# Startup loads of norm gains, attention sinks and forget-gate bias moved between queues and to later points, with the sink reordering moved into the unit loop

A Trainium2 kernel in raw Bass, reviewed for correctness before it was run.

## The reference

~~~python
import math
import jax, jax.numpy as jnp
from jax import lax
import numpy as np
D_MODEL = 2048
BATCH = 1
SEQ = 256
DEPTH = 2
N_MIXERS = 2
HEAD_DIM = 64
N_HEADS = D_MODEL // HEAD_DIM
SWA_KV_HEADS = 8
SWA_GROUP = N_HEADS // SWA_KV_HEADS
WINDOW = 128
BLOCK = 128
ROPE_THETA = 500000.0
ROT_DIM = HEAD_DIM // 4
D_FF = int(math.ceil((8 * D_MODEL / 3) / 256) * 256)
N_SWA = (DEPTH + 1) // 2
N_FOX = DEPTH // 2
RMS_EPS = 1e-6
kernel_name = "hybrid_swa_sink_fox_swiglu_sandwich"
def rmsnorm(x, g):
    x32 = x.astype(jnp.float32)
    y = x32 * lax.rsqrt(jnp.mean(x32 * x32, axis=-1, keepdims=True) + RMS_EPS) * g.astype(jnp.float32)
    return y.astype(x.dtype)
def rotary_tables(positions, dtype):
    inv_freq = ROPE_THETA ** (-jnp.arange(0, ROT_DIM, 2, dtype=jnp.float32) / ROT_DIM)
    ang = positions.astype(jnp.float32)[..., None] * inv_freq
    return jnp.cos(ang)[:, :, None, :].astype(dtype), jnp.sin(ang)[:, :, None, :].astype(dtype)
def partial_rotary(x, cos, sin):
    xr, xp = x[..., :ROT_DIM], x[..., ROT_DIM:]
    x1, x2 = xr[..., :ROT_DIM // 2], xr[..., ROT_DIM // 2:]
    rot = jnp.concatenate([x1 * cos - x2 * sin, x2 * cos + x1 * sin], axis=-1)
    return jnp.concatenate([rot, xp], axis=-1)
def swa_sink_attention(h, w_in, sinks, w_out, cos, sin):
    B, S, _ = h.shape
    nblk = S // BLOCK
    qkv = h @ w_in
    qd, kd = N_HEADS * HEAD_DIM, SWA_KV_HEADS * HEAD_DIM
    q = qkv[..., :qd].reshape(B, S, N_HEADS, HEAD_DIM)
    k = qkv[..., qd:qd + kd].reshape(B, S, SWA_KV_HEADS, HEAD_DIM)
    v = qkv[..., qd + kd:].reshape(B, S, SWA_KV_HEADS, HEAD_DIM)
    q = partial_rotary(q, cos, sin)
    k = partial_rotary(k, cos, sin)
    qb = q.reshape(B, nblk, BLOCK, SWA_KV_HEADS, SWA_GROUP, HEAD_DIM)
    def band(t):
        tb = t.reshape(B, nblk, BLOCK, SWA_KV_HEADS, HEAD_DIM)
        prev = jnp.pad(tb[:, :-1], ((0, 0), (1, 0), (0, 0), (0, 0), (0, 0)))
        return jnp.concatenate([prev, tb], axis=2)
    kband, vband = band(k), band(v)
    scale = HEAD_DIM ** -0.5
    s = jnp.einsum('bnqkgd,bnskd->bnkgqs', qb, kband).astype(jnp.float32) * scale
    q_loc = jnp.arange(BLOCK)[:, None]
    s_loc = jnp.arange(2 * BLOCK)[None, :]
    rel = BLOCK + q_loc - s_loc
    in_win = (rel >= 0) & (rel < WINDOW)
    has_prev = (jnp.arange(nblk) > 0)[:, None, None] | (s_loc >= BLOCK)[None]
    valid = (in_win[None] & has_prev)[None, :, None, None]
    s = jnp.where(valid, s, -jnp.inf)
    sink = sinks.astype(jnp.float32).reshape(SWA_KV_HEADS, SWA_GROUP)[None, None, :, :, None, None]
    m = jnp.maximum(jnp.max(s, axis=-1, keepdims=True), sink)
    p = jnp.exp(s - m)
    denom = jnp.sum(p, axis=-1, keepdims=True) + jnp.exp(sink - m)
    probs = (p / denom).astype(v.dtype)
    out = jnp.einsum('bnkgqs,bnskd->bnqkgd', probs, vband).reshape(B, S, N_HEADS * HEAD_DIM)
    return out @ w_out
def forgetting_attention(h, w_in, b_f, w_out):
    B, S, _ = h.shape
    nblk = S // BLOCK
    hd = N_HEADS * HEAD_DIM
    proj = h @ w_in
    q = proj[..., :hd].reshape(B, S, N_HEADS, HEAD_DIM)
    k = proj[..., hd:2 * hd].reshape(B, S, N_HEADS, HEAD_DIM)
    v = proj[..., 2 * hd:3 * hd].reshape(B, S, N_HEADS, HEAD_DIM)
    f_logit = proj[..., 3 * hd:]
    log_f = jax.nn.log_sigmoid(f_logit.astype(jnp.float32) + b_f.astype(jnp.float32))
    c = jnp.transpose(jnp.cumsum(log_f, axis=1), (0, 2, 1))
    key_pos = jnp.arange(S)
    scale = HEAD_DIM ** -0.5
    def block(i):
        start = i * BLOCK
        qi = lax.dynamic_slice_in_dim(q, start, BLOCK, axis=1)
        ci = lax.dynamic_slice_in_dim(c, start, BLOCK, axis=2)
        s = jnp.einsum('bqhd,bshd->bhqs', qi, k).astype(jnp.float32) * scale
        s = s + ci[..., :, None] - c[:, :, None, :]
        t_pos = start + jnp.arange(BLOCK)
        s = jnp.where(key_pos[None, :] <= t_pos[:, None], s, -jnp.inf)
        p = jax.nn.softmax(s, axis=-1).astype(v.dtype)
        return jnp.einsum('bhqs,bshd->bqhd', p, v)
    out = lax.map(block, jnp.arange(nblk))
    out = jnp.transpose(out, (1, 0, 2, 3, 4)).reshape(B, S, hd)
    return out @ w_out
def swiglu_ffn(h, w_gate_up, w_down):
    gu = h @ w_gate_up
    gate, up = gu[..., :D_FF], gu[..., D_FF:]
    return (jax.nn.silu(gate) * up) @ w_down
def setup_inputs(seed: int = 0) -> dict:
    key = jax.random.key(seed)
    ks = jax.random.split(key, 10)
    f32 = jnp.float32
    x = jax.random.normal(ks[0], (BATCH, SEQ, D_MODEL), f32)
    positions = jnp.broadcast_to(jnp.arange(SEQ, dtype=jnp.int32), (BATCH, SEQ)).astype(jnp.int32)
    norm_gains = 1.0 + 0.05 * jax.random.normal(ks[1], (DEPTH, 4, D_MODEL), f32)
    swa_in_dim = (N_HEADS + 2 * SWA_KV_HEADS) * HEAD_DIM
    swa_w_in = jax.random.normal(ks[2], (N_SWA, D_MODEL, swa_in_dim), f32) * D_MODEL ** -0.5
    swa_sinks = 0.5 * jax.random.normal(ks[3], (N_SWA, N_HEADS), f32)
    swa_w_out = jax.random.normal(ks[4], (N_SWA, N_HEADS * HEAD_DIM, D_MODEL), f32) * (N_HEADS * HEAD_DIM) ** -0.5
    fox_in_dim = 3 * N_HEADS * HEAD_DIM + N_HEADS
    fox_w_in = jax.random.normal(ks[5], (N_FOX, D_MODEL, fox_in_dim), f32) * D_MODEL ** -0.5
    fox_b_f = 2.0 + 0.5 * jax.random.normal(ks[6], (N_FOX, N_HEADS), f32)
    fox_w_out = jax.random.normal(ks[7], (N_FOX, N_HEADS * HEAD_DIM, D_MODEL), f32) * (N_HEADS * HEAD_DIM) ** -0.5
    ffn_w_gate_up = jax.random.normal(ks[8], (DEPTH, D_MODEL, 2 * D_FF), f32) * D_MODEL ** -0.5
    ffn_w_down = jax.random.normal(ks[9], (DEPTH, D_FF, D_MODEL), f32) * D_FF ** -0.5
    return {"x": x, "positions": positions, "norm_gains": norm_gains,
            "swa_w_in": swa_w_in, "swa_sinks": swa_sinks, "swa_w_out": swa_w_out,
            "fox_w_in": fox_w_in, "fox_b_f": fox_b_f, "fox_w_out": fox_w_out,
            "ffn_w_gate_up": ffn_w_gate_up, "ffn_w_down": ffn_w_down}
def reference(x, positions, norm_gains, swa_w_in, swa_sinks, swa_w_out,
              fox_w_in, fox_b_f, fox_w_out, ffn_w_gate_up, ffn_w_down):
    cos, sin = rotary_tables(positions, x.dtype)
    for i in range(DEPTH):
        g = norm_gains[i]
        h = rmsnorm(x, g[0])
        if i % N_MIXERS == 0:
            j = i // N_MIXERS
            y = swa_sink_attention(h, swa_w_in[j], swa_sinks[j], swa_w_out[j], cos, sin)
        else:
            j = i // N_MIXERS
            y = forgetting_attention(h, fox_w_in[j], fox_b_f[j], fox_w_out[j])
        x = x + rmsnorm(y, g[1])
        h = rmsnorm(x, g[2])
        y = swiglu_ffn(h, ffn_w_gate_up[i], ffn_w_down[i])
        x = x + rmsnorm(y, g[3])
    return x
_drawn_inputs = setup_inputs
def setup_inputs(seed=0):
    import zlib
    import numpy as np
    out = dict(_drawn_inputs(seed))
    spreads = {}
    factors = {}
    for name, (base, spread) in spreads.items():
        noise = np.random.default_rng([zlib.crc32(name.encode()), seed]).standard_normal(out[name].shape)
        drawn = base * np.exp(spread * noise) if base else spread * noise
        out[name] = __import__('jax').numpy.asarray(drawn.astype(out[name].dtype))
    for name, factor in factors.items():
        out[name] = (out[name] * factor).astype(out[name].dtype)
    return out
~~~

## The kernel before

This version passed the check below.

Parts that the change does not touch are left out, as marked.

~~~python
from contextlib import ExitStack
import concourse.bass as bass
import numpy as np
from concourse import mybir
from concourse.alu_op_type import AluOpType as ALU
F32 = mybir.dt.float32
F32R = mybir.dt.float32r
I32 = mybir.dt.int32
ACT = mybir.ActivationFunctionType
AX = mybir.AxisListType
P = 128
D = 2048
SEQ = 256
NT = SEQ // P
KT = D // P
CH = 512
NC_D = D // CH
DH = 64
NH = D // DH
GH = CH // DH
NG = NH // GH
KV = 8
D_FF = 5632
FG = D_FF // CH
ROT = DH // 4
HALF = ROT // 2
EPS = 1e-6
SCALE = DH ** -0.5
THETA = 500000.0
NEG = -1.0e30
LOWEST = -3.0e38
ON_PE = 1
UT = 16
STEPS = NT * UT
RING = 24
STAGE = 8
PAIR = 2
NSTAGE = STAGE // PAIR
LOOP_UNITS = 3
LT = LOOP_UNITS * UT
SWA_UNITS = 2 + NG
FOX_UNITS = 3 * NG
U_SWA = 0
U_SWA_OUT = U_SWA + SWA_UNITS
U_FFN = [U_SWA_OUT + NC_D, 0]
U_FOX = U_FFN[0] + 3 * FG
U_FOX_OUT = U_FOX + FOX_UNITS
U_FFN[1] = U_FOX_OUT + NC_D
U_END = U_FFN[1] + 3 * FG
STD = dict(scores={8: (0, 1), 22: (2, 3)},
# ... lines 51 to 55 left out
LAST = dict(scores={8: (0, 1), 24: (2,), 31: (3,)},
# ... lines 57 to 61 left out
FOX = dict(scores={14: (0, 1), 34: (2, 3)},
# ... lines 63 to 66 left out
FOX_LAST = dict(scores={18: (0, 1), 38: (2,), 50: (3,)},
# ... lines 68 to 71 left out
QK_ATTENDED = 22
HP = GH // 2
X0_STEPS = {1: (22, 24, 26, 28), 2: (25, 27, 29, 31), 3: (22, 24, 26, 28)}
X0_REST_STEPS = {1: (24, 26, 28, 30), 2: (27, 29, 31, 32), 3: (24, 26, 28, 30)}
Y_GAIN_STEPS = {2: (23, 28, 30), 4: (23, 27)}
X_STEPS = {1: (8, 11, 14, 18), 2: (11, 13, 15, 19), 3: (8, 11, 14, 18)}
X_REST_STEPS = {1: (10, 13, 16, 20), 2: (8, 12, 15, 20), 3: (10, 13, 16, 20)}
FG_STEPS = dict(split=34, gate=42, copy=44, turn=46, z=48, exp=50, log=52, cumulate=56, read=57)
HIDDEN_TURNED = {(1, 17): (0, 0), (1, 19): (0, 1), (2, 1): (1, 0), (2, 3): (1, 1)}
HIDDEN_HI = {(1, 25): 0, (2, 5): 1}
HIDDEN_LO = {(1, 23): 0, (2, 5): 1}
HIDDEN_LO_LAST = {(1, 23): 0, (2, 9): 1}
Q = 32
KEYS_TURNED = (1, 4, 7, 13)
QUERIES_TURNED = (18, 22)
EARLY_O = {20: (0, 0), 22: (1, 0), 24: (2, 0), 28: (0, 1), 30: (1, 1)}
EARLY_O_FOX = {17: (0, 0), 18: (1, 0), 19: (2, 0), 20: (3, 0), 22: (4, 0), 24: (5, 0), 28: (0, 1), 30: (1, 1)}
LATE_O = {0: [(2, 1)], 3: [(3, 0), (3, 1)], 14: [(4, 0), (4, 1)], 31: [(5, 0), (5, 1)],
          44: [(6, 0), (6, 1)], 66: [(7, 0), (7, 1)]}
LATE_O_FOX = {0: [(2, 1)], 2: [(3, 1)], 4: [(4, 1)], 6: [(5, 1)], 34: [(6, 0), (6, 1)], 56: [(7, 0), (7, 1)]}
OUT_LAST = tuple((c, t, 12, 16) for c in range(3) for t in range(2))
OUT_PHASES = ((0, 0, 0, 6), (0, 1, 0, 6), (0, 0, 6, 8), (0, 1, 6, 8), (1, 0, 0, 8), (1, 1, 0, 8),
              (0, 0, 8, 10), (0, 1, 8, 10), (1, 0, 8, 10), (1, 1, 8, 10), (2, 0, 0, 10), (2, 1, 0, 10),
              (0, 0, 10, 12), (0, 1, 10, 12), (1, 0, 10, 12), (1, 1, 10, 12), (2, 0, 10, 12), (2, 1, 10, 12)) + OUT_LAST
OUT_PHASES_FOX = ((0, 0, 0, 10), (0, 1, 0, 10), (0, 0, 10, 12), (0, 1, 10, 12),
                  (1, 0, 0, 12), (1, 1, 0, 12), (2, 0, 0, 12), (2, 1, 0, 12)) + OUT_LAST
OUT_STEPS = [[(c, t, j) for c, t, first, end in phases for j in range(first, end)] for phases in (OUT_PHASES, OUT_PHASES_FOX)]
OUT_TILES = [[(c, j) for c, t, j in steps if t == 0] for steps in OUT_STEPS]
INTERLEAVED = 3
OUT_READ = {77: (0, 0), 81: (0, 1), 85: (1, 0), 89: (1, 1), 93: (2, 0), 97: (2, 1)}
OUT_GAIN = {84: (0, 0), 88: (1, 0), 92: (0, 1), 98: (1, 1), 102: (0, 2), 106: (1, 2)}
# ... lines 103 to 118 left out
TR = transposes_in_order()
TR_LOOP = TR[("qk", U_FOX + 7, 1)] - TR[("qk", U_FOX + 4, 1)]
def build(nc, x, positions, norm_gains, swa_w_in, swa_sinks, swa_w_out,
          fox_w_in, fox_b_f, fox_w_out, ffn_w_gate_up, ffn_w_down, out):
    with ExitStack() as ctx:
        def sb(name, shape, dt=F32):
            return ctx.enter_context(nc.sbuf_tensor(name, shape, dt))
        def sem(name):
            return ctx.enter_context(nc.semaphore(name))
# ... lines 128 to 137 left out
        rope_s = sb("rope_s", [P, NT, ROT])
        sinks = sb("sinks", [P, NH])
        sinks_p = sb("sinks_p", [P, NH])
        b_f = sb("b_f", [P, NH])
        ones = sb("ones", [P, 1])
        inv_freq = sb("inv_freq", [P, HALF])
# ... lines 144 to 157 left out
        KB = 1024
# ... lines 159 to 188 left out
        rope_tmp = at("rope_tmp", 44 * KB + 256, [P, GH, ROT])
        gains_in = at("gains_in", 0, [P, P])
        trig = at("trig", 1 * KB, [P, 8, NT, HALF])
        bank = [ctx.enter_context(nc.psum_tensor(f"bank{b}", [P, CH], F32)) for b in range(8)]
# ... lines 193 to 198 left out
        x_loaded = [sem(f"x_loaded{n}") for n in range(NT * NC_D)]
        gains_loaded, pos_loaded, sinks_loaded, bf_loaded, sinks_turned = (
            sem(n) for n in ("gains_loaded", "pos_loaded", "sinks_loaded", "bf_loaded", "sinks_turned"))
        consts_made, gains_tr, gains_made, trig_step, rope_made = (sem(n) for n in ("consts_made", "gains_tr", "gains_made", "trig_step", "rope_made"))
        ident_made, rope_part = sem("ident_made"), sem("rope_part")
# ... lines 204 to 231 left out
        cum_dram = nc.dram_tensor("cum_scratch", (NH, SEQ), F32, kind="Internal").ap()
        p_dram = [nc.dram_tensor(f"p_scratch{m}", (P, 6 * P), F32, kind="Internal").ap() for m in range(HP)]
        first_dram = [nc.dram_tensor(f"first_scratch{m}", (P, 6 * P), F32, kind="Internal").ap() for m in range(HP)]
        def weights(u, i, pr):
            def cols(w, first, row=0):
                return w[row + pr * PAIR * P:row + (pr + 1) * PAIR * P, bass.ds(first, CH)].rearrange("(k p) n -> p k n", p=P)
            n_out, kp = out_chunk(u), pr
            if n_out is not None and n_out < INTERLEAVED:
                n_out, j = OUT_TILES[u >= U_FOX][UT * n_out + PAIR * pr]
                kp = j // PAIR
            if u < U_SWA_OUT:
# ... lines 243 to 249 left out
            if u < U_FOX or u >= U_FFN[1]:
# ... lines 251 to 253 left out
                if part < 2:
                    return cols(ffn_w_gate_up[layer], g * CH + part * D_FF)
                n, k = divmod(pr, 2)
                return ffn_w_down[layer][bass.ds(g * CH + k * PAIR * P, PAIR * P), n * CH:(n + 1) * CH].rearrange(
                    "(k p) n -> p k n", p=P)
# ... lines 259 to 320 left out
        def groups(u, s):
            for v, at_step in ((u - 3, s + 3 * STEPS), (u - 2, s + 2 * STEPS), (u - 1, s + STEPS), (u, s)):
                G = attended(v)
# ... lines 324 to 387 left out
                eng.wait_ge(tile_used, UT * u + (4 * (n + 1) if ffn and ffn[2] == 2 else UT) + LT * i)
            elif ffn is None:
                eng.wait_ge(proj_done, mixer_unit(u) + 1 + LOOP_UNITS * i)
            elif ffn[2] < 2:
                eng.wait_ge((gate_done, up_done)[ffn[2]], ffn[0] * FG + ffn[1] + 1 + i)
            else:
                eng.wait_ge(down_done, NC_D * (ffn[0] * FG + ffn[1]) + n + 1 + NC_D * i)
        def x_part(b, t, q):
            k = NT * q + t if b == 0 else NC_D * t + q
            return NT * NC_D * b + k, x_ps[k % NC_D]
        def y_gain_count(b, t, q):
            k = NT * q + t if b % 2 else NC_D * t + q
            return 8 * (b - 1) + k + 1
        ENDS = {U_FFN[0] - 1: 1, U_FOX - 1: 2, U_FFN[1] - 1: 3, U_END - 1: 4}
        block = ctx.enter_context(nc.Block())
        @block.sync
        def _(sp):
            def load_x(t, q):
                sp.dma_start(x_sb[:, t, col(q)], x[0, tok(t), col(q)]).then_inc(x_loaded[2 * q + t], 16)
            def store_probabilities(G, m):
                sp.wait_ge(first_turned, HP * G + m + 1)
                if G > 0:
                    sp.wait_ge(first_loaded[m % 2], 64 * (2 * (G - 1) + m // 2 + 1))
                sp.dma_start(first_dram[m], first_blocks[m % 2][:, :, :].rearrange("p b r -> p (b r)")).then_inc(first_stored[m % 2], 16)
            def load_probabilities(G, m):
                sp.wait_ge(first_stored[m % 2], 16 * (2 * G + m // 2 + 1))
                if G > 0 or m > 1:
                    sp.wait_ge(pv_done, 2 * G + m // 2)
                blocks = first_dram[m].rearrange("(a j) (b r) -> b j a r", a=P // Q, b=P // Q)
                for b in range(P // Q):
                    sp.dma_start(p_f[Q * b:Q * (b + 1), m % 2, :, :, :].rearrange("p a n i -> p a (n i)"), blocks[b]).then_inc(first_loaded[m % 2], 16)
            def carry_probabilities(u, pr):
                v, s = (u - 1, 4 * pr - 12) if pr > 2 else (u - 2, 4 * pr + 20)
                for G in range(NG):
                    when, at_step = (STD, LAST)[G == NG - 1], STEPS * (v - 3 - G) + s
                    if at_step in when["stored"]:
                        store_probabilities(G, when["stored"][at_step])
                    if at_step in when["loaded"]:
                        load_probabilities(G, when["loaded"][at_step])
            def unit(u, i):
                for pr in range(UT // PAIR):
                    if u == 0 and pr != 1:
                        load_x(pr % 2, pr // 2)
                    pair = u * (UT // PAIR) + pr
                    slot = pair % NSTAGE
                    if pair >= NSTAGE:
                        sp.wait_ge(raw_loaded[slot], 16)
                        sp.wait_ge(lo_ready, PAIR * (pair - NSTAGE + 1) + LT * i)
                    to = stage[:, slot * PAIR:(slot + 1) * PAIR, :]
                    if U_SWA_OUT <= u < U_FFN[0]:
                        for a, rows in enumerate(weights(u, i, pr)):
                            sp.dma_start(to[DH * a:DH * (a + 1)], rows).then_inc(raw_loaded[slot], 16)
                    else:
                        sp.dma_start(to, weights(u, i, pr)).then_inc(raw_loaded[slot], 16)
                    if u == 0 and pr == 1:
                        load_x(1, 0)
                    if u < U_FFN[0]:
                        carry_probabilities(u, pr)
            whole_program(lambda n: sp.Fori(0, n), unit)
            for t in range(NT):
                for q in range(NC_D):
                    if (t, q) == (1, ON_PE):
                        continue
                    if (t, q) == (1, NC_D - 1):
                        for h in range(2):
                            sp.wait_ge(x_new, 8 * 3 + 4 * t + q + h)
                            sp.dma_start(out[0, tok(t), half(h)], x_sb[:, t, half(h)]).then_inc(stored, 16)
                        continue
                    sp.wait_ge(x_new, 8 * 3 + 4 * t + q + (0 if t and q > ON_PE else 1))
                    sp.dma_start(out[0, tok(t), col(q)], x_sb[:, t, col(q)]).then_inc(stored, 16)
            sp.wait_ge(stored, 16 * NT * NC_D)
            sp.wait_ge(pe_stored, 16)
        @block.scalar
        def _(act):
            act.dma_start(gains_in[:, :], norm_gains.rearrange("l g (k p) -> (l g k) p", p=P)).then_inc(gains_loaded, 16)
            def round_tile(u, i, j):
                n = u * UT + j
                pair = n // PAIR
                if j % PAIR == 0:
                    act.wait_ge(raw_loaded[pair % NSTAGE], loads_before(pair) + 16 * LT // STAGE * i)
                if n >= RING:
                    act.wait_ge(tile_used, n - RING + 1 + LT * i)
                row = gain_row(u)
                src = stage[:, n % STAGE, :]
                if row is None:
                    nc.scalar.activation(ring_hi[:, n % RING, :], src, ACT.Identity).then_inc(hi_ready, 1)
                else:
                    nc.scalar.activation(ring_hi[:, n % RING, :], src, ACT.Identity,
                                         scale=g_t[:, row * KT + j:row * KT + j + 1]).then_inc(hi_ready, 1)
            def x_heads(b, t, q):
                n, ps = x_part(b, t, q)
                act.wait_ge(xt_done, n + 1)
                nc.scalar.activation(a_hi[:, 4 * q:4 * q + 4, tok(t)],
                                     ps[:, :].rearrange("p (k m) -> p k m", k=4), ACT.Identity).then_inc(xt_hi, 1)
            def x_squares(b, t):
                act.wait_ge(xt_done, x_part(b, t, NC_D - 1)[0] + 1)
                nc.scalar.activation(y_sb[:, t, :], x_sb[:, t, :], ACT.Square, accum_out=xsq[:, t:t + 1]).then_inc(x_squared, 1)
            def chunk_squares(t, q):
                nc.scalar.activation(y_sb[:, t, col(q)], x_sb[:, t, col(q)], ACT.Square,
                                     accum_out=ssq[:, t, q:q + 1]).then_inc(x_squared, 1)
            def read_projection(u, i, t):
                wait_swept(act, u, i, t)
                n = out_chunk(u)
                if n is not None:
                    ps = out_bank(u, t)
                    nc.scalar.activation(y_sb[:, t, col(n)], ps[:, :], ACT.Identity)
                    nc.scalar.activation(ps[:, :], ps[:, :], ACT.Square,
                                         accum_out=ssq[:, t, n:n + 1]).then_inc(proj_read, 1)
                    return
                act.wait_ge(pre_rstd, (0 if u < U_FOX else 4) + t + 1)
                if is_v(u):
                    if u >= U_FOX + 3:
                        act.wait_ge(pv_done, 2 * (NG + (u - U_FOX) // 3) + 2 * i)
                    dst = v_sb[:, t, :]
                else:
                    wait_stg_turned(act, u, i, t)
                    dst = stg[:, t, :]
                src = out_bank(u, t)[:, :]
# ... lines 506 to 647 left out
        def _(dve):
# ... lines 649 to 733 left out
            def masked_max(G, i, j):
# ... lines 735 to 738 left out
                if G < NG:
                    if n >= 4:
                        dve.wait_ge(first_turned, (n - 4) // 2 + 1)
                    init = sinks[:, GH * G + 4 * a + m:GH * G + 4 * a + m + 1]
                    add = mask[:, :, :].rearrange("p a b -> p (a b)")
                else:
# ... lines 745 to 773 left out
            def forget_gate(s):
# ... lines 775 to 784 left out
                if s == FG_STEPS["z"]:
                    dve.wait_ge(bf_loaded, 16)
                    dve.wait_ge(z_done, 1)
                    nc.vector.tensor_reduce(fz[:, 5], gate_ps[1][:, 0:NT * 2 * NH].rearrange("p (t c h) -> p t h c", t=NT, c=2),
                                            AX.X, ALU.add).then_inc(z_summed, 1)
                    dve.wait_ge(z_summed, 1)
                    for t in range(NT):
                        dve.wait_ge(pre_rstd, 2 * 2 + t + 1)
                        last = nc.vector.scalar_tensor_tensor(out=fz[:, 0, t, :], in0=fz[:, 5, t, :], scalar=pre_r[:, t:t + 1],
                                                              in1=b_f[:, :], op0=ALU.mult, op1=ALU.add)
                    last.then_inc(fz_dve, 1)
                    dve.wait_ge(fz_dve, 1)
                    nc.vector.scalar_tensor_tensor(out=fz[:, 1], in0=fz[:, 0], scalar=-1.0, in1=fz[:, 0],
                                                   op0=ALU.mult, op1=ALU.min).then_inc(fz_dve, 1)
                if s == FG_STEPS["log"]:
                    dve.wait_ge(fz_act, 2)
                    nc.vector.scalar_tensor_tensor(out=fz[:, 4], in0=fz[:, 0], scalar=0.0, in1=fz[:, 3],
                                                   op0=ALU.min, op1=ALU.subtract).then_inc(fz_dve, 1)
            def read_cumulated():
                dve.wait_ge(cum_done, 1)
                dve.wait_ge(z_done, 1)
                nc.vector.tensor_scalar(cum_t[:, :], gate_ps[0][0:NH, 0:SEQ], -1.0 / SCALE, None, ALU.mult).then_inc(cum_made, 1)
            def unit(u, i):
                ffn = ffn_part(u)
                for s in range(STEPS):
                    n = out_chunk(u)
                    if n is not None and STEPS * n + s in OUT_GAIN:
                        y_gain(1 if u < U_FOX else 3, *OUT_GAIN[STEPS * n + s])
                    if u in ENDS:
                        b = ENDS[u]
                        if b % 2 == 0 and s in (7, 11, 15):
                            y_gain(b, 0, (s - 7) // 4)
                        if s == 17:
                            y_mean(b, 0)
                            y_gain(b, 0, NC_D - 1)
                        if s in (17, 18, 19, 20):
                            residual_sum(b, 0, s - 17)
                        if b % 2 == 0 and s in Y_GAIN_STEPS[b]:
                            y_gain(b, 1, Y_GAIN_STEPS[b].index(s))
                        if b < 4 and s in X0_REST_STEPS[b]:
                            x_rests(b, 0, X0_REST_STEPS[b].index(s))
                    if u - 1 in ENDS:
                        b = ENDS[u - 1]
                        if STEPS + s in X0_REST_STEPS[b]:
                            x_rests(b, 0, X0_REST_STEPS[b].index(STEPS + s))
                        if s == 1:
                            y_mean(b, 1)
                            y_gain(b, 1, NC_D - 1)
                        if s in (1, 2, 3, 4):
                            residual_sum(b, 1, s - 1)
                        if s in X_REST_STEPS[b]:
                            x_rests(b, 1, X_REST_STEPS[b].index(s))
                        if s in (18, 27):
                            x_mean(b, s // 27)
                    if ffn is None:
                        for v, t in qk_copied(u, s):
                            if v == 0 or v >= U_FOX:
                                read_transposed(v, i, t)
                        if u + 1 == U_SWA_OUT and s in EARLY_O:
                            o_rests(0, *EARLY_O[s])
                        if u + 1 == U_FOX_OUT and s in EARLY_O_FOX:
                            o_rests(1, *EARLY_O_FOX[s])
                        if n is not None:
                            for kp, t in (LATE_O if u < U_FOX else LATE_O_FOX).get(STEPS * n + s, ()):
                                o_rests(0 if u < U_FOX else 1, kp, t)
                        if U_FOX <= u < U_FOX_OUT:
                            part = (u - U_FOX) % 3
                            if part == 1 and s in KEYS_TURNED:
                                turn_keys(u - 1, i, KEYS_TURNED.index(s))
                            if part == 1 and s in QUERIES_TURNED:
                                turn_queries(u, i, QUERIES_TURNED.index(s))
                        if U_FOX <= u <= U_FOX + 1:
                            forget_gate(s + STEPS * (u - U_FOX))
                        if s + STEPS * (u - U_FOX) == FG_STEPS["read"]:
                            read_cumulated()
                    for G, when, at_step in groups(u, s):
                        for j in when["maxima"].get(at_step, ()):
                            masked_max(G, i, j)
                        if at_step in when["scaled"]:
                            normalise(G, i, when["scaled"][at_step])
                            turn_probabilities(G, i, when["scaled"][at_step])
                    if ffn:
                        layer, g, part = ffn
                        f = layer * FG + g
                        if (part, s) in ((1, 17), (2, 1)):
                            t = 0 if part == 1 else 1
                            dve.wait_ge(gate_read, 2 * f + t + 1 + 2 * i)
                            wait_swept(dve, u if part == 1 else u - 1, i, t)
                            nc.vector.scalar_tensor_tensor(out=h_sb[:, t, :], in0=main[2 + t][:, :], scalar=pre_r[:, t:t + 1],
                                                           in1=h_sb[:, t, :], op0=ALU.mult, op1=ALU.mult).then_inc(hidden, 1)
                        if (part, s) in HIDDEN_TURNED and not turned_on_pe(g, HIDDEN_TURNED[part, s][0]):
                            turn_hidden(layer, g, i, *HIDDEN_TURNED[part, s])
                        lo_steps = HIDDEN_LO_LAST if g == FG - 1 else HIDDEN_LO
                        if (part, s) in lo_steps:
                            t = lo_steps[part, s]
                            dve.wait_ge(ht_hi, 2 * f + t + 1 + 2 * i)
                            nc.vector.tensor_tensor(h_lo[:, :, tok(t)], hidden_transposed(g, t), h_hi[:, :, tok(t)].bitcast(F32),
                                                    ALU.subtract).then_inc(ht_lo, 1)
# ... lines 883 to 918 left out
                if n == 0:
                    dve.wait_ge(pos_loaded, 16)
                    dve.wait_ge(consts_made, 1)
                    last = nc.vector.tensor_copy(pos_f[:, :], pos_i[:, :])
                else:
                    dve.wait_ge(trig_step, n)
                if n == 1:
                    for t in range(NT):
                        last = nc.vector.tensor_scalar(trig[:, 0, t, :], inv_freq[:, :], pos_f[:, t:t + 1], None, ALU.mult)
                elif n == 2:
                    last = nc.vector.tensor_scalar(trig[:, 1], trig[:, 0], 1.0 / two_pi, magic, ALU.mult, ALU.add)
                elif n == 3:
                    last = nc.vector.tensor_scalar(trig[:, 1], trig[:, 1], magic, None, ALU.subtract)
                elif n in (4, 5, 6):
                    c = (c1, c2, two_pi - c1 - c2)[n - 4]
                    last = nc.vector.scalar_tensor_tensor(out=trig[:, 0], in0=trig[:, 1], scalar=-c, in1=trig[:, 0],
                                                          op0=ALU.mult, op1=ALU.add)
                elif n == 7:
                    last = nc.vector.tensor_scalar(trig[:, 4], trig[:, 0], 3.1415925, -3.1415925, ALU.min, ALU.max)
                elif n == 8:
                    last = nc.vector.scalar_tensor_tensor(out=trig[:, 5], in0=trig[:, 4], scalar=-1.0, in1=trig[:, 4],
                                                          op0=ALU.mult, op1=ALU.min)
                elif n == 9:
                    last = nc.vector.tensor_scalar(trig[:, 5], trig[:, 5], float(np.pi / 2), None, ALU.add)
                last.then_inc(trig_step, 1)
            dve.wait_ge(gains_tr, 1)
            nc.vector.tensor_copy(g_t[:, :], tr_ps[:, 0:P]).then_inc(gains_made, 1)
            dve.wait_ge(gains_made, 1)
            x_rests(0, 0, 0)
            for j in range(UT):
                rest_tile(0, 0, j)
                if j % 2 == 1 and j > 1:
                    x_rests(0, j // 2 % 2, j // 4)
                if 4 <= j < 14:
                    rotary_angle(j - 4)
            dve.wait_ge(rope_made, 1)
            for h in range(2):
                part = slice(h * HALF, (h + 1) * HALF)
                nc.vector.tensor_copy(rope_c[:, :, part], trig[:, 7])
                last = nc.vector.tensor_scalar(rope_s[:, :, part], trig[:, 6], -1.0 if h == 0 else 1.0, None, ALU.mult)
            last.then_inc(rope_made, 1)
            for t in range(NT):
                x_mean(0, t)
            dve.wait_ge(sinks_loaded, 16)
            nc.vector.tensor_copy(sinks_p[:, :].rearrange("p (g m a) -> p g m a", g=NG, a=2),
                                  sinks[:, :].rearrange("p (g a m) -> p g m a", g=NG, a=2)).then_inc(sinks_turned, 1)
            dve.wait_ge(sinks_turned, 1)
            whole_program(lambda n: dve.Fori(0, n), unit)
            y_gain(4, 1, NC_D - 2)
            y_mean(4, 1)
            y_gain(4, 1, NC_D - 1)
            dve.wait_ge(post_rstd, 8)
            for q in range(NC_D - 1):
                if q != ON_PE:
                    residual_sum(4, 1, q)
            dve.wait_ge(y_gained, 8 * 4)
            for h in range(2):
                nc.vector.scalar_tensor_tensor(out=x_sb[:, 1, half(h)], in0=y_sb[:, 1, half(h)], scalar=post_r[:, 1:2],
                                               in1=x_sb[:, 1, half(h)], op0=ALU.mult, op1=ALU.add).then_inc(x_new, 1)
        @block.gpsimd
        def _(pool):
            nc.gpsimd.memset(ident[:, :], 0.0).then_inc(ident_made, 1)
            pool.wait_ge(ident_made, 1)
            nc.gpsimd.affine_select(out=ident[:, :], in_=ident[:, :], compare_op=ALU.not_equal, fill=1.0, base=0,
                                    pattern=[[-1, P]], channel_multiplier=1).then_inc(ident_made, 1)
            with nc.allow_non_contiguous_dma(reason="256 positions"):
                pool.dma_start(pos_i[:, :], positions.rearrange("b (t p) -> p (b t)", p=P)).then_inc(pos_loaded, 16)
            pool.dma_start(sinks[:, :], swa_sinks[0, :].partition_broadcast(P)).then_inc(sinks_loaded, 16)
            pool.dma_start(b_f[:, :], fox_b_f[0, :].partition_broadcast(P)).then_inc(bf_loaded, 16)
            nc.gpsimd.memset(mask[:, :, :], 0.0)
            nc.gpsimd.memset(ones[:, :], 1.0)
            nc.gpsimd.memset(half_pow[:, :], -0.5)
            freq = np.float32(THETA) ** (-np.arange(0, ROT, 2, dtype=np.float32) / np.float32(ROT))
            for k in range(HALF):
                last = nc.gpsimd.memset(inv_freq[:, k:k + 1], float(freq[k]))
            last.then_inc(consts_made, 1)
            pool.wait_ge(consts_made, 1)
            for a in (0, 2):
                nc.gpsimd.affine_select(out=mask[:, a, :], in_=mask[:, a, :], compare_op=ALU.is_ge, fill=NEG, base=0,
                                        pattern=[[-1, P]], channel_multiplier=1)
            nc.gpsimd.affine_select(out=mask[:, 1, :], in_=mask[:, 1, :], compare_op=ALU.is_gt, fill=NEG, base=0,
                                    pattern=[[1, P]], channel_multiplier=-1).then_inc(consts_made, 1)
            def rstd(src, dst, t, meaned, count, done):
                pool.wait_ge(meaned, count)
                nc.gpsimd.tensor_tensor(dst[:, t:t + 1], src[:, t:t + 1], half_pow[:, :], ALU.pow).then_inc(done, 1)
            def post(b, t):
                rstd(post_ms, post_r, t, post_mean, 2 * (b - 1) + t + 1, post_rstd)
            def rope(u, t):
                r = max(u - 1, 0)
                pool.wait_ge(proj_read, 2 * u + t + 1)
                v = stg[:, t, :].rearrange("p (h d) -> p h d", d=DH)
                tmp = rope_tmp
                if 2 * r + t > 0:
                    pool.wait_ge(roped, 2 * r + t)
                c = rope_c[:, t, :].unsqueeze(1).to_broadcast([P, GH, ROT])
                s1 = rope_s[:, t, 0:HALF].unsqueeze(1).to_broadcast([P, GH, HALF])
                s2 = rope_s[:, t, HALF:ROT].unsqueeze(1).to_broadcast([P, GH, HALF])
                nc.gpsimd.tensor_tensor(tmp[:, :, 0:HALF], v[:, :, HALF:ROT], s1, ALU.mult)
                nc.gpsimd.tensor_tensor(tmp[:, :, HALF:ROT], v[:, :, 0:HALF], s2, ALU.mult).then_inc(rope_part, 1)
                n = 2 * (2 * r + t)
                pool.wait_ge(rope_part, n + 1)
                nc.gpsimd.tensor_tensor(v[:, :, 0:ROT], v[:, :, 0:ROT], c, ALU.mult).then_inc(rope_part, 1)
                pool.wait_ge(rope_part, n + 2)
                nc.gpsimd.tensor_tensor(v[:, :, 0:ROT], v[:, :, 0:ROT], tmp[:, :, :], ALU.add).then_inc(roped, 1)
            def set_sinks(G, m):
                h = GH * G + 2 * m
                if h >= 4:
                    pool.wait_ge(exped, h - 2)
                b = 2 * m % 4
                nc.gpsimd.tensor_copy(prob[:, b:b + 2, P:3 * P + NT:2 * P + 1],
                                      sinks_p[:, h:h + 2].unsqueeze(2).to_broadcast([P, 2, NT])).then_inc(sink_set, 1)
            def load_cum(c, j):
                pool.dma_start(cum_b[:, j % 4, :], cum_dram[GH * c + j:GH * c + j + 1, :].to_broadcast([P, SEQ])).then_inc(
                    cum_loaded[j % 4], 16)
            def store_probabilities(c, m):
                pool.wait_ge(p_turned, HP * c + m + 1)
                pool.dma_start(p_dram[m], p_blocks[:, :, :].rearrange("p b r -> p (b r)")).then_inc(p_stored, 16)
            def load_probabilities(c, m):
                pool.wait_ge(p_stored, 16 * (HP * c + m + 1))
                pool.wait_ge(pv_done, 2 * (NG + c) + m // 2)
                blocks = p_dram[m].rearrange("(a j) (b r) -> b j a r", a=P // Q, b=P // Q)
                for b in range(P // Q):
                    pool.dma_start(p_f[Q * b:Q * (b + 1), m % 2, :, :, :].rearrange("p a n i -> p a (n i)"), blocks[b]).then_inc(p_loaded[m % 2], 16)
            def bias(c, j):
                n = GH * c + j
                pool.wait_ge(cum_loaded[j % 4], 16 * (GH // 4 * c + j // 4 + 1))
                if n < 4:
                    pool.wait_ge(first_turned, HP * NG)
                else:
                    pool.wait_ge(p_turned, (n - 4) // 2 + 1)
                cb = cum_b[:, j % 4, :]
                pb = prob[:, j % 4, :]
                later = pb[:, columns(1)]
                nc.gpsimd.tensor_tensor(pb[:, columns(0)], cb[:, 0:P], mask[:, 0, :], ALU.add)
                nc.gpsimd.tensor_copy(later[:, 0:P], cb[:, 0:P])
                nc.gpsimd.tensor_tensor(later[:, P:SEQ], cb[:, P:SEQ], mask[:, 2, :], ALU.add).then_inc(biased, 1)
                if n + 4 < GH * NG:
                    pool.wait_ge(biased, n + 1)
                    load_cum((n + 4) // GH, (n + 4) % GH)
            def load_gains(b):
                layer, which = divmod(b - 1, 2)
                pool.dma_start(g_b[:, :], norm_gains[layer, 2 * which + 1, :].partition_broadcast(P)).then_inc(gb_loaded, 16)
            for t in range(NT):
                rstd(pre_ms, pre_r, t, pre_mean, t + 1, pre_rstd)
            pool.wait_ge(rope_made, 2)
            for u in (0, 2, 3, 4, 5, 6):
                if u >= 3:
                    set_sinks(u - 3, 2)
                    set_sinks(u - 3, 3)
                if u < 6:
                    rope(u, 0)
                    if u >= 2:
                        set_sinks(u - 2, 0)
                        set_sinks(u - 2, 1)
                    rope(u, 1)
            for layer in range(2):
                pool.wait_ge(pv_done, 2 * NG * (layer + 1))
                load_gains(2 * layer + 1)
                for b in (2 * layer + 1, 2 * layer + 2):
                    post(b, 0)
                    if b == 2:
                        pool.wait_ge(tile_used, UT * U_FOX)
                        pool.dma_start(fg_raw[:, :, :], fox_w_in[0][:, 3 * D:3 * D + NH].rearrange("(k p) n -> p k n", p=P)).then_inc(fg_loaded, 16)
                    post(b, 1)
                    if b < 4:
                        for t in range(NT):
                            rstd(pre_ms, pre_r, t, pre_mean, 2 * b + t + 1, pre_rstd)
                    if b == 2 * layer + 1:
                        pool.wait_ge(y_gained, 8 * b)
                        load_gains(b + 1)
                if layer == 0:
                    nc.gpsimd.memset(tri[:, :], 1.0).then_inc(tri_made, 1)
                    pool.wait_ge(tri_made, 1)
                    nc.gpsimd.affine_select(out=tri[:, :], in_=tri[:, :], compare_op=ALU.is_ge, fill=0.0, base=0,
                                            pattern=[[1, P]], channel_multiplier=-1).then_inc(tri_made, 1)
                    pool.wait_ge(cum_made, 1)
                    pool.dma_start(cum_dram, cum_t[:, :]).then_inc(cum_stored, 16)
                    pool.wait_ge(cum_stored, 16)
                    pool.wait_ge(y_gained, 16)
                    for j in range(4):
                        load_cum(0, j)
                    for c in range(NG):
                        for j in range(4):
                            bias(c, j)
                        store_probabilities(c, 0)
                        bias(c, 4)
                        bias(c, 5)
                        load_probabilities(c, 0)
                        store_probabilities(c, 1)
                        bias(c, 6)
                        bias(c, 7)
                        load_probabilities(c, 1)
                        for m in (2, 3):
                            store_probabilities(c, m)
                        for m in (2, 3):
                            load_probabilities(c, m)
        @block.tensor
        def _(pe):
            def product(dst, hi_a, lo_a, hi_w, lo_w, start, stop):
                nc.tensor.matmul(dst, hi_a, hi_w, start=start, stop=False)
                nc.tensor.matmul(dst, hi_a, lo_w, start=False, stop=False)
                return nc.tensor.matmul(dst, lo_a, hi_w, start=False, stop=stop)
# ... lines 1121 to 1317 left out
            keep_busy(6)
            pe.wait_ge(gains_loaded, 16)
            nc.tensor.transpose(tr_ps[:, 0:P], gains_in[:, :], ident[:, :]).then_inc(gains_tr, 1)
            transpose_x(0, 0, 0)
            keep_busy(5)
# ... lines 1323 to 1327 left out
INPUTS = ["x", "positions", "norm_gains", "swa_w_in", "swa_sinks", "swa_w_out", "fox_w_in", "fox_b_f", "fox_w_out",
          "ffn_w_gate_up", "ffn_w_down"]
def kernel(**inputs):
# ... lines 1331 to 1334 left out
    handles = [nc.dram_tensor(name, a.shape, mybir.dt.from_np(a.dtype), kind="ExternalInput").ap() for name, a in arrays.items()]
    result = nc.dram_tensor("out", arrays["x"].shape, F32, kind="ExternalOutput").ap()
# ... lines 1337 to 1339 left out
~~~

## The change

The change shortens the start of the kernel by taking loads that are not needed at once out of the opening stretch. The norm gains go out on the SP queue right behind the first piece of x instead of on the ACT queue. The sinks are fetched after the first rotary step and reordered by VectorE at unit 2, step 7, and GpSimd waits for that reordering before it copies sinks into the probability tiles. The forget-gate bias is fetched only when SWA attention has finished.

~~~diff
--- before.py
+++ after.py
@@ -427,8 +427,10 @@
             def unit(u, i):
                 for pr in range(UT // PAIR):
                     if u == 0 and pr != 1:
                         load_x(pr % 2, pr // 2)
+                    if u == 0 and pr == 0:
+                        sp.dma_start(gains_in[:, :], norm_gains.rearrange("l g (k p) -> (l g k) p", p=P)).then_inc(gains_loaded, 16)
                     pair = u * (UT // PAIR) + pr
                     slot = pair % NSTAGE
                     if pair >= NSTAGE:
                         sp.wait_ge(raw_loaded[slot], 16)
@@ -458,9 +460,8 @@
             sp.wait_ge(stored, 16 * NT * NC_D)
             sp.wait_ge(pe_stored, 16)
         @block.scalar
         def _(act):
-            act.dma_start(gains_in[:, :], norm_gains.rearrange("l g (k p) -> (l g k) p", p=P)).then_inc(gains_loaded, 16)
             def round_tile(u, i, j):
                 n = u * UT + j
                 pair = n // PAIR
                 if j % PAIR == 0:
@@ -835,8 +836,12 @@
                         if s in X_REST_STEPS[b]:
                             x_rests(b, 1, X_REST_STEPS[b].index(s))
                         if s in (18, 27):
                             x_mean(b, s // 27)
+                    if (u, s) == (2, 7):
+                        dve.wait_ge(sinks_loaded, 16)
+                        nc.vector.tensor_copy(sinks_p[:, :].rearrange("p (g m a) -> p g m a", g=NG, a=2),
+                                              sinks[:, :].rearrange("p (g a m) -> p g m a", g=NG, a=2)).then_inc(sinks_turned, 1)
                     if ffn is None:
                         for v, t in qk_copied(u, s):
                             if v == 0 or v >= U_FOX:
                                 read_transposed(v, i, t)
@@ -958,12 +963,8 @@
                 last = nc.vector.tensor_scalar(rope_s[:, :, part], trig[:, 6], -1.0 if h == 0 else 1.0, None, ALU.mult)
             last.then_inc(rope_made, 1)
             for t in range(NT):
                 x_mean(0, t)
-            dve.wait_ge(sinks_loaded, 16)
-            nc.vector.tensor_copy(sinks_p[:, :].rearrange("p (g m a) -> p g m a", g=NG, a=2),
-                                  sinks[:, :].rearrange("p (g a m) -> p g m a", g=NG, a=2)).then_inc(sinks_turned, 1)
-            dve.wait_ge(sinks_turned, 1)
             whole_program(lambda n: dve.Fori(0, n), unit)
             y_gain(4, 1, NC_D - 2)
             y_mean(4, 1)
             y_gain(4, 1, NC_D - 1)
@@ -982,10 +983,8 @@
             nc.gpsimd.affine_select(out=ident[:, :], in_=ident[:, :], compare_op=ALU.not_equal, fill=1.0, base=0,
                                     pattern=[[-1, P]], channel_multiplier=1).then_inc(ident_made, 1)
             with nc.allow_non_contiguous_dma(reason="256 positions"):
                 pool.dma_start(pos_i[:, :], positions.rearrange("b (t p) -> p (b t)", p=P)).then_inc(pos_loaded, 16)
-            pool.dma_start(sinks[:, :], swa_sinks[0, :].partition_broadcast(P)).then_inc(sinks_loaded, 16)
-            pool.dma_start(b_f[:, :], fox_b_f[0, :].partition_broadcast(P)).then_inc(bf_loaded, 16)
             nc.gpsimd.memset(mask[:, :, :], 0.0)
             nc.gpsimd.memset(ones[:, :], 1.0)
             nc.gpsimd.memset(half_pow[:, :], -0.5)
             freq = np.float32(THETA) ** (-np.arange(0, ROT, 2, dtype=np.float32) / np.float32(ROT))
@@ -1066,15 +1065,21 @@
                     set_sinks(u - 3, 2)
                     set_sinks(u - 3, 3)
                 if u < 6:
                     rope(u, 0)
+                    if u == 0:
+                        pool.dma_start(sinks[:, :], swa_sinks[0, :].partition_broadcast(P)).then_inc(sinks_loaded, 16)
+                    if u == 2:
+                        pool.wait_ge(sinks_turned, 1)
                     if u >= 2:
                         set_sinks(u - 2, 0)
                         set_sinks(u - 2, 1)
                     rope(u, 1)
             for layer in range(2):
                 pool.wait_ge(pv_done, 2 * NG * (layer + 1))
                 load_gains(2 * layer + 1)
+                if layer == 0:
+                    pool.dma_start(b_f[:, :], fox_b_f[0, :].partition_broadcast(P)).then_inc(bf_loaded, 16)
                 for b in (2 * layer + 1, 2 * layer + 2):
                     post(b, 0)
                     if b == 2:
                         pool.wait_ge(tile_used, UT * U_FOX)
~~~

## The check

The check is the build for the chip, then a run in the instruction-level simulator with its race detector on. The run must end, and the outputs must be finite and agree with the reference within bounds. The ways it can end:

A. it passes
B. a data race: two accesses to the same memory (SBUF, PSUM or DRAM) that nothing orders, a PSUM bank conflict among them
C. a semaphore race: a wait that different increments can meet, or an increment or clear that is not ordered with a wait and can change what the wait sees
D. deadlock or hang: instructions wait on each other for ever, whether the build finds the cycle, the simulator stops, or the run times out
E. NaN or inf turns up in an output or on the way
F. wrong values: finite, but they differ from the reference by more than the check allows
G. a read of memory that was never written or still holds another tile's data, or an access out of bounds
H. the build refuses the kernel: no space, an operand or instruction that the hardware rules do not allow, or a check of the builder such as low-precision accumulation
I. the chip stops the program with an error

## The review, before the run

**`sinks`: one DMA write, VectorE readers.** GpSimd now issues the load after `rope(0, 0)`. VectorE waits `dve.wait_ge(sinks_loaded, 16)` at `(u, s) == (2, 7)`. That is one increment of 16 against one wait of 16.

The other visible reader is `masked_max`, through `init = sinks[...]`. It runs on VectorE, so it is covered if it comes later in that stream. Group 0's queries are projected in unit 2, after K and V in units 0 and 1. SP's `STEPS * (v - 3 - G) + s` puts group 0's base at unit 3, and its first scores are at step 8. Even with a base of unit 2, step 8 follows step 7, and the new block stands before the `groups(u, s)` loop. Safe.

**`sinks_p`: VectorE writes, GpSimd reads.** The old code ordered this only transitively, because VectorE finished the copy before its unit loop. The copy is now late, so a direct edge is needed. `pool.wait_ge(sinks_turned, 1)` supplies it at `u == 2`, before `set_sinks(0, 0)`, which is the first call: the `u >= 3` calls come later in the GpSimd stream. One increment, one wait. `u` is a Python integer, and unit 2 is an SWA unit. The visible `i` terms with looped counts belong to FOX and FFN, so the copy should be emitted once.

**Deadlock through the new waits.** VectorE at (2, 7) needs GpSimd to have passed `rope(0, 0)`, which waits `proj_read >= 1`, the reading of unit 0. Unit 0's 16 `rest_tile` calls run before the unit loop, so its sweep does not need VectorE at (2, 7). ACT and SP run ahead only by the 24-slot ring and the 8-slot stage. What they need before reading unit 0 comes from VectorE work in units 0 and 1 or early in unit 2.

In the other direction, GpSimd waits for `sinks_turned` after `rope(2, 0)`, which itself needs unit 2 swept. VectorE at (2, 7) needs neither `set_sinks(0, 0)` nor `rope(2, 1)`. No cycle.

**Removed `dve.wait_ge(sinks_turned, 1)`.** It also acted as a VectorE self-fence before the loop, so its loss could expose a same-engine read after write. The preceding writes are `rope_c` and `rope_s` (read by GpSimd after `rope_made >= 2`), the outputs of `x_mean` (GpSimd waits `pre_mean`) and the rests (for PE). `g_t` has its own `gains_made` wait. The visible unit 0 code reads none of the unfenced results on VectorE. Safe as far as shown.

**`gains_in`.** The write moves from the ACT queue to SP with the same access pattern and the same 16. PE still has `pe.wait_ge(gains_loaded, 16)` before the transpose, and SP waits for nothing before issuing it, since at pair 0 it stands before the `pair >= NSTAGE` test. The buffer overlays an arena at offset 0. Later users were already ordered after the PE read, and that chain is unchanged. The block sits in `unit` under `u == 0 and pr == 0`, so it is issued once.

**`b_f`.** The load is issued after `pool.wait_ge(pv_done, 8)` and `load_gains(1)`, only for `layer == 0`. The visible reader is `forget_gate` at step 48, which is unit U_FOX + 1, step 16, behind `dve.wait_ge(bf_loaded, 16)`. GpSimd reaches the DMA before `post(1, 0)`, which the first residual needs, so VectorE cannot reach the wait first and block it.

**The rest.** `mask`, `ones`, `half_pow`, `inv_freq` and both `consts_made` increments keep their order, and nothing was ordered through the two removed early DMAs. Shapes, dtypes and numerics are the same. PSUM use is untouched.

**Least trust:** the delayed `sinks` chain, because `attended`, `qk_copied` and part of `masked_max` are not shown. An omitted reader of `sinks`, `sinks_p` or `b_f` could race.

A 92%, B 3%, C 1%, D 2%, E 0.3%, F 0.5%, G 0.7%, H 0.4%, I 0.1%.

Forecast: A.

## The result

The version passed the check. It also gave the right result on a Trainium2 chip.

## Which parts matter

Each of these was run through the same check:

- the change without its part at lines 962 to 965 (from `dve.wait_ge(sinks_loaded, 16)`) of the kernel before: failed with a data race ("RaceCondition: Single-core race (core 0) / READ(sinks_p) without proper synchronization with prior op WRITE(sinks_p) which is DVE instruction #83, but this READ is only synchronized with DVE instructions through #79. / Prior Instruction I-4643 : DVE TensorCopy wait:S[sinks_loaded]>=16 out=[dt.float32@sinks_p_set:[[32, 128], [1, 32]]] in=[dt.float32@sinks_set:[[32, 128], [8, 4], [1, 4], [4, 2]]]  update:S[sinks_turned]++1")
- the change without its part at lines 986 to 987 (from `pool.dma_start(sinks[:, :], swa_sinks[0, :].partition_broadcast(P)).th`) of the kernel before: failed with a data race ("RaceCondition: Single-core race (core 0) / WRITE(sinks) without proper synchronization with prior op WRITE(sinks) that updates sinks_loaded to 16, but this WRITE only waited on sinks_loaded >= 0. Both are SDMA packets (numbered per (queue, engine) ring, over the whole run, in the order their producers registered them): prior is packets on SWDGE queue 0 (qPoolDynamic) engines 0,1,2,3,4,5,6,7,8,9,10,11,12,13,14,15 (#1 on engine 0); current is packets on SWDGE queue 0 (qPoolDynamic) engines 0,1,2,3,4,5,6,7,8,9,10,11,12,13,14,15 (#3 on engine 0): same ring (")
- the change without its part at lines 1070 to 1077 (from `if u >= 2:`) of the kernel before: read memory that it had not written, or went out of bounds ("RuntimeError: Attempt to read data for sbuf tensor sinks_p (id: 18) accessed memory that's uninitialized")

## Why

**`sinks_p`, written by VectorE and read by GpSimd.** The copy now runs inside VectorE's unit loop, so its place in code no longer puts it ahead of GpSimd's reads. The new `pool.wait_ge(sinks_turned, 1)` at `u == 2` does. It stands before `set_sinks(u - 2, 0)`, the first call in GpSimd's stream, since the `u >= 3` calls come later. The count is one increment against a wait of 1.

The run that kept the old copy before the loop shows how exact that count must be. With two copies, `sinks_turned` goes to 2 while the wait asks for 1. The first copy can meet the wait while the second still writes. The detector reported `READ(sinks_p) without proper synchronization` against a VectorE `TensorCopy` that ends in `update:S[sinks_turned]++1`. The two copies have the same operands, so the message alone does not say which one it names; the count points to the later one. The run also shows that `rope(2, 0)`, with its wait on the projection, does not by itself order the read after that copy.

**`sinks`, written by DMA.** One load remains, after `rope(0, 0)`, and `dve.wait_ge(sinks_loaded, 16)` at `(2, 7)` matches its 16. The run that kept the early loads as well failed with `WRITE(sinks) without proper synchronization with prior op WRITE(sinks)`. Both writes were on the same ring, and being on one ring was not accepted as an order. Deleting the old line was therefore part of moving the load.

**The GpSimd part as a whole.** Without it there is no `sinks` load, no wait and no `b_f` load. VectorE's wait for 16 can then never be met, and GpSimd goes on to read `sinks_p` unwritten, as the tool said. This run removes all three together, so it does not show what the wait alone contributes. Dropping only the wait is not run.

**No cycle.** In GpSimd's order, `rope(0, 0)` comes first, then the load, and later the wait on `sinks_turned`. VectorE at `(2, 7)` waits for the load, and the load waits for `proj_read` to reach 1. In the run that kept the old copy, VectorE had to wait for that same load before entering its unit loop at all. That run still got as far as the `sinks_p` race, so the first half of unit 0 is read without any VectorE work from the loop. Had the load been placed behind the `sinks_turned` wait, GpSimd and VectorE would have waited on each other (not run).

**`gains_in`.** SP issues the only load, once, under `u == 0 and pr == 0`, before any SP wait. `pe.wait_ge(gains_loaded, 16)` still orders the transpose after it. Keeping the ACT load as well would have given two unordered writes, as with `sinks` (not run).

**`b_f`.** GpSimd issues the load after `pv_done` reaches 8 and before `post(1, 0)`. The reader is at gate step 48, which is unit U_FOX + 1, step 16, behind `dve.wait_ge(bf_loaded, 16)`. By then VectorE has passed the layer's first residual, which needs `post`.

**Not settled.** No run isolates the `gains_in` move, the `b_f` move or the removed `dve.wait_ge(sinks_turned, 1)`. For these, the full pass and the lines above are the evidence. No run shown says whether the start became shorter.

## On a chip

The version also gave the right result on a Trainium2 chip, so a wrong value on that run is excluded. The Trainium skill's page "VectorE: DVE Perf Modes" reports, as measured, stale reads between consecutive VectorE instructions with no semaphore between them; the removed self-wait could have guarded an unfenced reader against that, and no such reader appears in the printed code. Nothing printed says whether the race detector would report such a read.

## The review in hindsight

The forecast was right. The deciding step was to see that the copy's old place before the loop had given the order only transitively, so "a direct edge is needed", and to match one `sinks_turned` increment to one wait ahead of the first `set_sinks`. The run with a second copy left in shows that no other path ordered the read after the late copy, and that the wait's count must match the increments.

The thinnest step was the deadlock argument: "What they need before reading unit 0 comes from VectorE work in units 0 and 1 or early in unit 2" names no line or count. The conclusion held. The same run shows more than was claimed, since unit 0's first half is read even while VectorE waits before its loop.

The review also checked that the copy is emitted once, but did not say that a leftover copy or load would itself be a race. The runs show that it would.

## What to carry to other kernels

When a load or a setup copy moves later, look for every reader that was ordered only by the old place in code and give it a wait on the new producer. Check that the old producer is gone: a second copy meant that a wait for 1 could pass too early, and a second load raced with the first even on the same DMA ring. Then place the moved producer and each new wait in the order of the issuing engine, so that no wait stands in front of a load that it depends on, directly or through another engine.
